# FFN fast-product set-up: PSUM priming of the accumulation banks, stage-0 weight-total banks, and the tensor engine's waits before the first products of a step

A Trainium2 kernel in raw Bass, reviewed for correctness before it was run.

## The reference

~~~python
import jax, jax.numpy as jnp
from jax import lax
import numpy as np
D_MODEL = 1024
BATCH = 1
SEQ = 512
DEPTH = 2
DEC_BATCH = 1
DEC_SEQ = 64
PAST_LEN = 128
CHUNK = 64
N_META = 16
N_AB = (DEPTH + 1) // 2
N_POOL = DEPTH // 2
A_HEADS = 4
A_DK = 128
A_DV = 128
A_KW = A_HEADS * A_DK
A_VW = A_HEADS * A_DV
B_HEADS = 4
B_DH = 128
B_QW = B_HEADS * B_DH
IDX_HEADS = 4
IDX_DIM = 64
TOPK_MAX = 256
Q_BLOCK = 128
MIX_W = A_VW + B_QW
IN_SPLITS = (A_KW, A_KW, A_VW, A_VW, B_QW, B_DH, B_DH, IDX_HEADS * IDX_DIM, IDX_DIM, IDX_HEADS)
IN_COLS = sum(IN_SPLITS)
ROPE_THETA = 500000.0
ROT_FRAC = 4
POOL_WINDOWS = (2, 4, 8, 16)
POOL_GROUP = D_MODEL // len(POOL_WINDOWS)
POOL_HIST = max(POOL_WINDOWS) - 1
D_FF = 2816
RMS_EPS = 1e-6
NEG_BIG = -1e30
kernel_name = 'hybrid_streaming_hgrn2_dsa_pool_step'
def rms_norm(x, g):
    xf = x.astype(jnp.float32)
    y = xf * lax.rsqrt(jnp.mean(xf * xf, axis=-1, keepdims=True) + RMS_EPS)
    return (y * g.astype(jnp.float32)).astype(x.dtype)
def swiglu(u, wg, wu, wd):
    return (jax.nn.silu(u @ wg) * (u @ wu)) @ wd
def rope_partial(x, pos):
    d = x.shape[-1]
    r = d // ROT_FRAC
    half = r // 2
    inv = ROPE_THETA ** (-jnp.arange(half, dtype=jnp.float32) / half)
    ang = pos.astype(jnp.float32)[:, None] * inv[None, :]
    cos = jnp.cos(ang)[None, :, None, :]
    sin = jnp.sin(ang)[None, :, None, :]
    xf = x.astype(jnp.float32)
    x1, x2, rest = xf[..., :half], xf[..., half:r], xf[..., r:]
    return jnp.concatenate([x1 * cos - x2 * sin, x2 * cos + x1 * sin, rest], axis=-1).astype(x.dtype)
def hgrn2_recurrence(q, k, v, log_f, s0):
    B, H, T, _ = q.shape
    nc = -(-T // CHUNK)
    pad = nc * CHUNK - T
    def blk(a):
        a = jnp.pad(a, ((0, 0), (0, 0), (0, pad), (0, 0)))
        return a.reshape(B, H, nc, CHUNK, a.shape[-1]).transpose(2, 0, 1, 3, 4)
    causal = jnp.tril(jnp.ones((CHUNK, CHUNK), dtype=bool))[:, :, None]
    def step(s, inp):
        qc, kc, vc, gc = inp
        b = jnp.cumsum(gc, axis=2)
        o_inter = jnp.einsum('bhtk,bhkv->bhtv', qc * jnp.exp(b), s)
        diff = b[:, :, :, None, :] - b[:, :, None, :, :]
        decay = jnp.where(causal, jnp.exp(jnp.where(causal, diff, 0.0)), 0.0)
        att = jnp.einsum('bhtk,bhsk,bhtsk->bhts', qc, kc, decay)
        o = o_inter + jnp.einsum('bhts,bhsv->bhtv', att, vc)
        b_last = b[:, :, -1:, :]
        s_new = jnp.exp(b_last[:, :, 0, :])[..., None] * s + jnp.einsum(
            'bhsk,bhsv->bhkv', kc * jnp.exp(b_last - b), vc)
        return s_new, o
    s_fin, o = lax.scan(step, s0, (blk(q), blk(k), blk(v), blk(log_f)))
    o = o.transpose(1, 2, 0, 3, 4).reshape(B, H, nc * CHUNK, -1)[:, :, :T]
    return o, s_fin
def dsa_attend(q, k, v, qi, ki, wi, q_chunk, k_chunk, topk):
    B, Tq, H, Dh = q.shape
    qb = min(Q_BLOCK, Tq)
    nb = -(-Tq // qb)
    pad = nb * qb - Tq
    def blocks(a):
        a = jnp.pad(a, [(0, 0), (0, pad)] + [(0, 0)] * (a.ndim - 2))
        return a.reshape((B, nb, qb) + a.shape[2:]).swapaxes(0, 1)
    qc_blocks = jnp.pad(q_chunk, (0, pad), mode='edge').reshape(nb, qb)
    kif = ki.astype(jnp.float32)
    def one(args):
        q_b, qi_b, wi_b, qc_b = args
        sc = jnp.einsum('bqhd,bkd->bqhk', qi_b.astype(jnp.float32), kif) * (IDX_DIM ** -0.5)
        score = jnp.einsum('bqhk,bqh->bqk', jax.nn.relu(sc), wi_b.astype(jnp.float32))
        adm = k_chunk[None, :] <= qc_b[:, None]
        score = jnp.where(adm[None], score, NEG_BIG)
        _, top_idx = lax.top_k(score, topk)
        valid = jnp.take_along_axis(jnp.broadcast_to(adm[None], score.shape), top_idx, axis=-1)
        kg = jax.vmap(lambda kb, ib: kb[ib])(k, top_idx)
        vg = jax.vmap(lambda vb, ib: vb[ib])(v, top_idx)
        s = jnp.einsum('bqhd,bqnd->bqhn', q_b.astype(jnp.float32), kg.astype(jnp.float32)) * (Dh ** -0.5)
        s = jnp.where(valid[:, :, None, :], s, NEG_BIG)
        p = jax.nn.softmax(s, axis=-1)
        return jnp.einsum('bqhn,bqnd->bqhd', p, vg.astype(jnp.float32)).astype(q.dtype)
    out = lax.map(one, (blocks(q), blocks(qi), blocks(wi), qc_blocks))
    return out.swapaxes(0, 1).reshape(B, nb * qb, H, Dh)[:, :Tq]
def ab_mixer(u, pos, q_chunk, past_k, past_v, past_ki, past_chunk, s0,
             w_in, w_out, lb, o_gain, q_gain, k_gain, topk):
    B, T, _ = u.shape
    z = u @ w_in
    split_at = [int(c) for c in np.cumsum(IN_SPLITS)[:-1]]
    aq, af, ai, ag, bq, bk, bv, bqi, bki, bw = jnp.split(z, split_at, axis=-1)
    qa = jax.nn.silu(aq.astype(jnp.float32)).reshape(B, T, A_HEADS, A_DK).transpose(0, 2, 1, 3)
    zf = af.astype(jnp.float32).reshape(B, T, A_HEADS, A_DK).transpose(0, 2, 1, 3)
    lb_h = lb.reshape(A_HEADS, 1, A_DK)
    lb_pos = lb_h > 0
    lb_safe = jnp.where(lb_pos, lb_h, 0.5)
    log_f = jnp.where(lb_pos,
                      jnp.logaddexp(jnp.log(lb_safe), jnp.log1p(-lb_safe) + jax.nn.log_sigmoid(zf)),
                      jax.nn.log_sigmoid(zf))
    ka = (1.0 - lb_h) * jax.nn.sigmoid(-zf)
    va = ai.astype(jnp.float32).reshape(B, T, A_HEADS, A_DV).transpose(0, 2, 1, 3)
    oa, s_fin = hgrn2_recurrence(qa, ka, va, log_f, s0.astype(jnp.float32))
    oa = oa.transpose(0, 2, 1, 3)
    oa = oa * lax.rsqrt(jnp.mean(oa * oa, axis=-1, keepdims=True) + RMS_EPS)
    oa = oa.reshape(B, T, A_VW) * o_gain.astype(jnp.float32) * jax.nn.sigmoid(ag.astype(jnp.float32))
    q = rope_partial(rms_norm(bq.reshape(B, T, B_HEADS, B_DH), q_gain), pos)
    k_new = rope_partial(rms_norm(bk.reshape(B, T, 1, B_DH), k_gain), pos)[:, :, 0]
    v_new = bv
    qi = rope_partial(bqi.reshape(B, T, IDX_HEADS, IDX_DIM), pos)
    ki_new = rope_partial(bki.reshape(B, T, 1, IDX_DIM), pos)[:, :, 0]
    wi = bw * (IDX_HEADS ** -0.5)
    k_all = jnp.concatenate([past_k.astype(k_new.dtype), k_new], axis=1)
    v_all = jnp.concatenate([past_v.astype(v_new.dtype), v_new], axis=1)
    ki_all = jnp.concatenate([past_ki.astype(ki_new.dtype), ki_new], axis=1)
    k_chunk = jnp.concatenate([past_chunk, q_chunk])
    ob = dsa_attend(q, k_all, v_all, qi, ki_all, wi, q_chunk, k_chunk, topk)
    merged = jnp.concatenate([oa.astype(u.dtype), ob.reshape(B, T, B_QW)], axis=-1)
    return merged @ w_out, k_new, v_new, ki_new, s_fin.astype(s0.dtype)
def pool_mixer(u, hist, pos, w_grp, scale):
    B, T, D = u.shape
    ue = jnp.concatenate([hist.astype(u.dtype), u], axis=1).astype(jnp.float32)
    cs = jnp.cumsum(ue, axis=1)
    cs = jnp.concatenate([jnp.zeros((B, 1, D), jnp.float32), cs], axis=1)
    end = cs[:, POOL_HIST + 1:]
    uf = ue[:, POOL_HIST:]
    outs = []
    for g, w in enumerate(POOL_WINDOWS):
        sl = slice(g * POOL_GROUP, (g + 1) * POOL_GROUP)
        start = cs[:, POOL_HIST + 1 - w: POOL_HIST + 1 - w + T, sl]
        cnt = jnp.minimum(w, pos + 1).astype(jnp.float32)[None, :, None]
        mean = (end[..., sl] - start) / cnt
        outs.append(jnp.einsum('btc,cd->btd', mean - uf[..., sl], w_grp[g].astype(jnp.float32)))
    y = jnp.concatenate(outs, axis=-1) * scale.astype(jnp.float32)
    return y.astype(u.dtype), ue[:, -POOL_HIST:].astype(u.dtype)
def setup_inputs(seed: int = 0) -> dict:
    key = jax.random.key(seed)
    ks = jax.random.split(key, 25)
    f32 = jnp.float32
    def nrm(k, shape, scale=1.0):
        return jax.random.normal(k, shape, f32) * scale
    def gain(k, shape):
        return 1.0 + 0.05 * jax.random.normal(k, shape, f32)
    return {
        'x_prompt': nrm(ks[0], (BATCH, SEQ, D_MODEL)),
        'x_sample': nrm(ks[1], (DEC_BATCH, DEC_SEQ, D_MODEL)),
        'cache_k': nrm(ks[2], (N_AB, DEC_BATCH, PAST_LEN, B_DH)),
        'cache_v': nrm(ks[3], (N_AB, DEC_BATCH, PAST_LEN, B_DH)),
        'cache_ki': nrm(ks[4], (N_AB, DEC_BATCH, PAST_LEN, IDX_DIM)),
        'state_hgrn': nrm(ks[5], (N_AB, DEC_BATCH, A_HEADS, A_DK, A_DV), 0.5),
        'state_pool': nrm(ks[6], (N_POOL, DEC_BATCH, POOL_HIST, D_MODEL)),
        'meta_tokens': nrm(ks[7], (N_META, D_MODEL)),
        'norm_ffn1': gain(ks[8], (DEPTH, D_MODEL)),
        'ffn1_wg': nrm(ks[9], (DEPTH, D_MODEL, D_FF), D_MODEL ** -0.5),
        'ffn1_wu': nrm(ks[10], (DEPTH, D_MODEL, D_FF), D_MODEL ** -0.5),
        'ffn1_wd': nrm(ks[11], (DEPTH, D_FF, D_MODEL), D_FF ** -0.5),
        'norm_mix': gain(ks[12], (DEPTH, D_MODEL)),
        'norm_ffn2': gain(ks[13], (DEPTH, D_MODEL)),
        'ffn2_wg': nrm(ks[14], (DEPTH, D_MODEL, D_FF), D_MODEL ** -0.5),
        'ffn2_wu': nrm(ks[15], (DEPTH, D_MODEL, D_FF), D_MODEL ** -0.5),
        'ffn2_wd': nrm(ks[16], (DEPTH, D_FF, D_MODEL), D_FF ** -0.5),
        'ab_w_in': nrm(ks[17], (N_AB, D_MODEL, IN_COLS), D_MODEL ** -0.5),
        'ab_w_out': nrm(ks[18], (N_AB, MIX_W, D_MODEL), MIX_W ** -0.5),
        'hgrn_lb_logits': nrm(ks[19], (N_AB, A_KW), 0.5),
        'hgrn_out_norm': gain(ks[20], (N_AB, A_VW)),
        'attn_q_norm': gain(ks[21], (N_AB, B_DH)),
        'attn_k_norm': gain(ks[22], (N_AB, B_DH)),
        'pool_w': nrm(ks[23], (N_POOL, len(POOL_WINDOWS), POOL_GROUP, POOL_GROUP), POOL_GROUP ** -0.5),
        'pool_scale': gain(ks[24], (N_POOL, D_MODEL)),
    }
def reference(x_prompt, x_sample, cache_k, cache_v, cache_ki, state_hgrn, state_pool,
              meta_tokens, norm_ffn1, ffn1_wg, ffn1_wu, ffn1_wd, norm_mix, norm_ffn2,
              ffn2_wg, ffn2_wu, ffn2_wd, ab_w_in, ab_w_out, hgrn_lb_logits, hgrn_out_norm,
              attn_q_norm, attn_k_norm, pool_w, pool_scale):
    Bp, Sp, D = x_prompt.shape
    Bs, Ts, _ = x_sample.shape
    P = cache_k.shape[2]
    hp = jnp.concatenate([jnp.broadcast_to(meta_tokens.astype(x_prompt.dtype)[None], (Bp, N_META, D)), x_prompt], axis=1)
    Tp = hp.shape[1]
    pos_p = jnp.arange(Tp, dtype=jnp.int32)
    chunk_p = jnp.where(pos_p < N_META, -1, (pos_p - N_META) // CHUNK)
    pos_s = P + jnp.arange(Ts, dtype=jnp.int32)
    chunk_s = pos_s // CHUNK
    past_chunk = jnp.arange(P, dtype=jnp.int32) // CHUNK
    topk_p = min(TOPK_MAX, Sp // 4)
    topk_s = min(TOPK_MAX, (P + Ts) // 4)
    empty_kv = jnp.zeros((Bp, 0, B_DH), hp.dtype)
    empty_ki = jnp.zeros((Bp, 0, IDX_DIM), hp.dtype)
    empty_c = jnp.zeros((0,), jnp.int32)
    s0_p = jnp.zeros((Bp, A_HEADS, A_DK, A_DV), jnp.float32)
    hist_p = jnp.zeros((Bp, POOL_HIST, D), hp.dtype)
    lb_soft = jax.nn.softmax(hgrn_lb_logits.astype(jnp.float32), axis=0)
    lb_all = jnp.cumsum(lb_soft, axis=0) - lb_soft[0]
    kp_l, vp_l, kip_l, sp_l, pp_l = [], [], [], [], []
    ks_l, vs_l, kis_l, ss_l, ps_l = [], [], [], [], []
    hs = x_sample
    for l in range(DEPTH):
        hp = hp + 0.5 * swiglu(rms_norm(hp, norm_ffn1[l]), ffn1_wg[l], ffn1_wu[l], ffn1_wd[l])
        hs = hs + 0.5 * swiglu(rms_norm(hs, norm_ffn1[l]), ffn1_wg[l], ffn1_wu[l], ffn1_wd[l])
        up = rms_norm(hp, norm_mix[l])
        us = rms_norm(hs, norm_mix[l])
        j = l // 2
        if l % 2 == 0:
            mp, kp, vp, kip, sp = ab_mixer(up, pos_p, chunk_p, empty_kv, empty_kv, empty_ki, empty_c, s0_p,
                                           ab_w_in[j], ab_w_out[j], lb_all[j], hgrn_out_norm[j],
                                           attn_q_norm[j], attn_k_norm[j], topk_p)
            ms, ks, vs, kis, ss = ab_mixer(us, pos_s, chunk_s, cache_k[j], cache_v[j], cache_ki[j], past_chunk,
                                           state_hgrn[j], ab_w_in[j], ab_w_out[j], lb_all[j], hgrn_out_norm[j],
                                           attn_q_norm[j], attn_k_norm[j], topk_s)
            kp_l.append(kp); vp_l.append(vp); kip_l.append(kip); sp_l.append(sp)
            ks_l.append(ks); vs_l.append(vs); kis_l.append(kis); ss_l.append(ss)
        else:
            mp, pp = pool_mixer(up, hist_p, pos_p, pool_w[j], pool_scale[j])
            ms, ps = pool_mixer(us, state_pool[j], pos_s, pool_w[j], pool_scale[j])
            pp_l.append(pp); ps_l.append(ps)
        hp = hp + mp
        hs = hs + ms
        hp = hp + 0.5 * swiglu(rms_norm(hp, norm_ffn2[l]), ffn2_wg[l], ffn2_wu[l], ffn2_wd[l])
        hs = hs + 0.5 * swiglu(rms_norm(hs, norm_ffn2[l]), ffn2_wg[l], ffn2_wu[l], ffn2_wd[l])
    y_prompt = hp[:, N_META:]
    return (y_prompt, hs,
            jnp.stack(kp_l), jnp.stack(vp_l), jnp.stack(kip_l), jnp.stack(sp_l), jnp.stack(pp_l),
            jnp.stack(ks_l), jnp.stack(vs_l), jnp.stack(kis_l), jnp.stack(ss_l), jnp.stack(ps_l))
_drawn_inputs = setup_inputs
def setup_inputs(seed=0):
    import zlib
    import numpy as np
    out = dict(_drawn_inputs(seed))
    spreads = {}
    factors = {'state_hgrn': 6.342,
     'hgrn_out_norm': 3.187,
     'attn_q_norm': 8.0,
     'norm_ffn2': 3.29,
     'pool_scale': 4.641}
    for name, (base, spread) in spreads.items():
        noise = np.random.default_rng([zlib.crc32(name.encode()), seed]).standard_normal(out[name].shape)
        drawn = base * np.exp(spread * noise) if base else spread * noise
        out[name] = __import__('jax').numpy.asarray(drawn.astype(out[name].dtype))
    for name, factor in factors.items():
        out[name] = (out[name] * factor).astype(out[name].dtype)
    return out
~~~

## The kernel before

This version gave wrong values:

~~~text
output 0 (1, 512, 1024): relative error 2.815e-01 (under 2e-2 is asked for); farthest at (0, 270, 897): 1.381026268005371 for -12.81417179107666
output 1 (1, 64, 1024): relative error 3.322e-01 (under 2e-2 is asked for); farthest at (0, 6, 539): 7.332273483276367 for -11.265535354614258
output 2 (1, 1, 528, 128): relative error 8.525e-02 (under 2e-2 is asked for); farthest at (0, 0, 320, 117): 0.2802521884441376 for -0.28594261407852173
output 3 (1, 1, 528, 128): relative error 8.408e-02 (under 2e-2 is asked for); farthest at (0, 0, 497, 91): -0.24218708276748657 for -0.7671983242034912
output 4 (1, 1, 528, 64): relative error 8.389e-02 (under 2e-2 is asked for); farthest at (0, 0, 378, 45): -1.5868432521820068 for -1.1559810638427734
output 5 (1, 1, 4, 128, 128): relative error 7.093e-02 (under 2e-2 is asked for); farthest at (0, 0, 0, 41, 32): -1.2226039171218872 for -0.9526234865188599
output 6 (1, 1, 15, 1024): relative error 2.682e-01 (under 2e-2 is asked for); farthest at (0, 0, 9, 148): 1.6047453880310059 for -0.22218838334083557
output 7 (1, 1, 64, 128): relative error 9.035e-02 (under 2e-2 is asked for); farthest at (0, 0, 24, 103): -1.113076090812683 for -1.57137930393219
output 8 (1, 1, 64, 128): relative error 9.153e-02 (under 2e-2 is asked for); farthest at (0, 0, 13, 59): -0.29802098870277405 for -0.721328616142273
output 9 (1, 1, 64, 64): relative error 8.933e-02 (under 2e-2 is asked for); farthest at (0, 0, 39, 23): -1.2582652568817139 for -0.8485344648361206
[cut]
~~~

Parts that the change does not touch are left out, as marked.

~~~python
from contextlib import ExitStack
import numpy as np
import concourse.bass as bass
from concourse import mybir
F32 = mybir.dt.float32
F16 = mybir.dt.float16
BF16 = mybir.dt.bfloat16
U32 = mybir.dt.uint32
AXIS_X = mybir.AxisListType.X
ACT = mybir.ActivationFunctionType
ALU = mybir.AluOpType
P = 128
D_MODEL, D_FF = 1024, 2816
SEQ, N_META, N_SAMPLE, PAST = 512, 16, 64, 128
N_PROMPT = SEQ + N_META
MAIN = 512
TAIL = N_PROMPT - MAIN
NT = N_PROMPT + N_SAMPLE
HALF = NT // 2
SMP0, TAIL0 = MAIN, MAIN + N_SAMPLE
DC = D_MODEL // P
FC = D_FF // P
HEADS, DH = 4, 128
IDX_HEADS, IDX_DIM = 4, 64
TOPK, TOPK_SAMPLE = SEQ // 4, (PAST + N_SAMPLE) // 4
CHUNK = 64
RMS_EPS = 1e-6
NEG_BIG = -1e30
TAKEN = -3e38
PAD_TOP = 3e38
ROPE_THETA = 500000.0
POOL_WINDOWS = (2, 4, 8, 16)
POOL_HIST = 15
FFN_UNITS = FC + DC
IN_UNITS = 20
OUT_UNITS = DC
UP_W, DN_W = 2 * DC * P, FC * P
QW = DC // 2 * P
STEP_W, MIX_W = 4 * QW, 7 * QW
WSLOT = 8 * QW
PAIRS = FC // 2
HEAD = 12
HEAD_PAIRS = HEAD // 2
FAST = "P1", "P5", "P6", "P2", "P7", "P3", "P4"
FIRST = "P1", "P2", "P5", "P3", "P6", "P7", "P4"
PRODUCTS = {"P1": (0, 0, 0), "P2": (1, 1, 0), "P5": (3, 2, 2), "P3": (6, 3, 2),
            "P6": (4, 4, 1), "P7": (5, 5, 1), "P4": (2, 6, 1)}
BEGINS = "P1", "P5"
EXPONENT = 0x7F800000
TINY = 2.0 ** -100
TINY_ROOT = 2.0 ** -70
VW = DH + IDX_HEADS
TILES = 5
ROWS = [P, P, P, P, N_SAMPLE + TAIL]
WIDTH = [144, 272, 400, 528, 528]
LEVELS = [64, 32, 16, 8, 4, 2, 1]
PASSES = [(kind, hp, h) for hp in range(2) for kind, h in [("level", h) for h in LEVELS] + [("diag", 0)]] + \
         [(kind, hp, 0) for kind in ("k", "q") for hp in range(2)]
DECAYS = [x for x in PASSES if x[0] != "diag"]
SEGMENTS = [(i * P, P) for i in range(4)] + [(SMP0, N_SAMPLE), (TAIL0, TAIL)]
FFN_OF_STAGE = {0: 0, 2: 1, 3: 2, 5: 3}
# ... lines 62 to 67 left out
def build(nc, d):
    with ExitStack() as ctx:
        def sb(name, shape, dt=F32):
            return ctx.enter_context(nc.sbuf_tensor(name, shape, dt))
        def sem(name):
            return ctx.enter_context(nc.semaphore(name))
        resid = sb("resid", [P, DC, NT])
        BIG = 42240
        big = sb("big", [P, BIG])
        XOP = 7 * (DC // 2) * HALF
# ... lines 78 to 94 left out
        square = work[:, 0:2 * NT].rearrange("p (b n) -> p b n", b=2)
        square_sum = sb("square_sum", [P, TILES * P])
        norm_work = work[:, 2 * NT:4 * NT]
        root, rnorm = norm_work[:, 0:NT], norm_work[:, NT:2 * NT]
        o_diag = (norm_work[:, 0:TILES * P], work[:, 0:TILES * P])
        diag = norm_work[:, 0:TILES * P].rearrange("p (t n) -> p t n", t=TILES)
        act_out = sb("act_out", [P, 2, NT])
        ones = sb("ones", [P, P])
        ones16 = sb("ones16", [P, P], BF16)
        ident = sb("ident", [P, P])
        eps = sb("eps", [P, 1])
        gains = sb("gains", [P, 6, DC])
        ARENA = BIG - PREP0
# ... lines 108 to 110 left out
        HN = (FC + 2) * NT
        hid_half = arena[:, 0:HN].rearrange("p (s n) -> p s n", n=HALF)
        hid = arena[:, 0:HN].rearrange("p (s n) -> p s n", n=NT)
        hid16 = arena[:, 0:HN].bitcast(F16).rearrange("p (s a n) -> p s a n", a=2, n=NT)
        xf = arena[:, HN - DC * NT:HN].rearrange("p (c n) -> p c n", c=DC)
        tf = arena[:, HN - 2 * DC * NT:HN - DC * NT].rearrange("p (q c n) -> p q c n", q=4, c=DC // 2)
        hid_pair = arena[:, 0:HN].rearrange("p (s h n) -> p s h n", h=2, n=HALF)
        tmp = arena[:, HN:HN + 4 * HALF].rearrange("p (b q n) -> p b q n", b=2, q=2)
        assert HN + 4 * HALF <= W16_0
        act4 = act_out[:, :, :].rearrange("p b (h n) -> p (b h) n", h=2)
        top = [0]
# ... lines 122 to 151 left out
        att = take(TILES * MAIN).rearrange("p (t h n) -> p t h n", t=TILES, h=HEADS)
        relu_sc = att.rearrange("p t h n -> p (t h n)")[:, 0:2 * 528].rearrange("p (b n) -> p b n", b=2)
        cache = take(3 * P).rearrange("p (c n) -> p c n", c=3)
        score = spare_a[:, 0:TILES * 528].rearrange("p (t n) -> p t n", t=TILES)
        w_vw = score.rearrange("p t n -> p (t n)")[:, 0:DC * VW].rearrange("p (c n) -> p c n", c=DC)
        vb = spare_a[:, TILES * 528:TILES * 528 + TILES * DH].rearrange("p (t n) -> p t n", t=TILES)
        v_tail = spare_a[:, TILES * 528 + TILES * DH:TILES * 528 + TILES * DH + DH]
        ropes = spare_b[0][:, 0:2 * NT].rearrange("p (b n) -> p b n", b=2)
        adm = spare_b[0][:, 2 * NT:2 * NT + 144]
        perms = spare_b[0][:, 2 * NT + 144:2 * NT + 144 + 2 * P].rearrange("p (c n) -> p c n", c=2)
        mask_bits = sb("mask_bits", [P, 8, P])
        masks = mask_bits[:].bitcast(mybir.dt.uint32)
        smalls = sb("smalls", [P, 256])
        wi = smalls[:, 0:20].rearrange("p (t h) -> p t h", t=TILES)
        rq = smalls[:, 20:40].rearrange("p (t h) -> p t h", t=TILES)
        lb_in, lb, lb_free, lb_ln, lb_on, lb_shift, lb_e = (smalls[:, 40 + 4 * i:44 + 4 * i] for i in range(7))
        cgain = smalls[:, 68:76]
        e_last = smalls[:, 76:100].rearrange("p (h s) -> p h s", h=HEADS)
        max8 = smalls[:, 100:108]
        mx, nbias, psumv, pinv = ([smalls[:, i:i + 4], smalls[:, j:j + 4]]
                                  for i, j in ((108, 202), (112, 206), (116, 210), (120, 214)))
        rqs = smalls[:, 124:144].rearrange("p (t h) -> p t h", t=TILES)
        pscale = smalls[:, 144:152]
        o_root, o_rnorm = smalls[:, 162:182], smalls[:, 182:202]
        root_tok, rnorm_tok = smalls[:, 152:157], smalls[:, 157:162]
        top[0] = 0
        UE = 2 * POOL_HIST + NT
        PP0, PS0 = POOL_HIST, 2 * POOL_HIST + N_PROMPT
        ue = take(DC * UE).rearrange("p (c n) -> p c n", c=DC)
        sums = take(DC * UE).rearrange("p (c n) -> p c n", c=DC)
        sums2 = take(DC * UE).rearrange("p (c n) -> p c n", c=DC)
        assert top[0] <= W16_0
        pooled = normed
        POOL_SHARE = (1, 2)
        w_pool = spare_a[:, 0:2048].rearrange("p (g k m n) -> p g k m n", g=4, k=2, m=2)
        inv_cnt = spare_a[:, 2048:2112].rearrange("p (g n) -> p g n", g=4)
        ps = ctx.enter_context(nc.psum_tensor("ps", [P, 8, 512], F32))
        psf = ps[:, :, :].rearrange("p b n -> p (b n)")
        rnorm_all = psf[:, 6 * 512:6 * 512 + NT]
        junk = [work.bitcast(F16)[:, 0:DN_W], xop.rearrange("p a q c n -> p (a q c n)")[:, 0:DN_W]]
        hall = [ps[:, 7, 304 + part:305 + part] for part in range(2)]
        gall = ps[:, 7, 8:14]
        def wall(stage, u, b, step):
            if isinstance(u, int) and u < 2:
                bank = {0: 4 + b, 2: 3, 3: 7 - 4 * b, 5: 7 - 4 * b}[stage]
            elif step or isinstance(u, int) and u == FC:
                bank = 7 - b
            else:
                bank = 7 - 4 * b
            return ps[:, bank, 300 + b:301 + b]
        def top_half(ap):
            return ap.bitcast(BF16)[:, 1:2]
        def state(i):
            return states_lo[:, i] if i < 3 else states_hi[:, i - 3]
        consts_in, ident_in = sem("consts_in"), sem("ident_in")
        resid_in = [sem("resid_in%d" % i) for i in range(4)]
        gains_in = sem("gains_in")
        weights_in = [sem("weights_in0"), sem("weights_in1")]
        unit_done = sem("unit_done")
        gmax_done, gall_done, gscale_done = sem("gmax_done"), sem("gall_done"), sem("gscale_done")
        wall_done = sem("wall_done")
        wexp_done, wdown_done = sem("wexp_done"), sem("wdown_done")
        wscale_done = sem("wscale_done")
        wback_done = sem("wback_done")
        whigh_done = sem("whigh_done")
        wlow_done = sem("wlow_done")
        hpart_done, hmax_done, hall_done, hscale_done = sem("hpart_done"), sem("hmax_done"), sem("hall_done"), sem("hscale_done")
        rpart_done = sem("rpart_done")
        part_mm = sem("part_mm")
        hhigh_done, hlow_done = sem("hhigh_done"), sem("hlow_done")
        x_scaled, x_mixed, x_mixed4 = sem("x_scaled"), sem("x_mixed"), sem("x_mixed4")
        x_high, x_low, x_low4 = sem("x_high"), sem("x_low"), sem("x_low4")
        rows_done, mix_done, whigh1_done = sem("rows_done"), sem("mix_done"), sem("whigh1_done")
        wlow1_done = sem("wlow1_done")
        prod_done = [sem("prod_done%d" % b) for b in range(2)]
        p1_done = [sem("p1_done%d" % b) for b in range(2)]
        p5_done = [sem("p5_done%d" % b) for b in range(2)]
        u2_done = [sem("u2_done%d" % b) for b in range(2)]
        c12_done = [sem("c12_done%d" % b) for b in range(2)]
        c22_done = [sem("c22_done%d" % b) for b in range(2)]
        silu1_done, hid1_done = sem("silu1_done"), sem("hid1_done")
        silu2_done, hid2_done = sem("silu2_done"), sem("hid2_done")
        ones_set = sem("ones_set")
        hid_done = sem("hid_done")
        silu_done = sem("silu_done")
        resid_done = sem("resid_done")
        square_done = sem("square_done")
        sumsq_zero = sem("sumsq_zero")
        sumsq_done = sem("sumsq_done")
# ... lines 241 to 258 left out
        def _(sync):
# ... lines 260 to 274 left out
            def load_ffn(f, first=True):
                if first:
                    load_first(f)
                with sync.Fori(1, PAIRS) as i:
                    for b in range(2):
                        sync.wait_ge(wlow1_done, 2 * i + b - 1 + f * FC)
                        sync.wait_ge(mix_done, 2 * i + b - 1 + f * FC)
                        load(d["w_up"][f], 2 * i + b, b, STEP_W)
# ... lines 283 to 304 left out
        def _(pool):
# ... lines 306 to 328 left out
            def mix_x(f):
                for k in range(2):
                    cs = slice(2 * k, 2 * k + 2)
                    pool.wait_ge(x_mixed, 6 * f + 2 + k + 1)
                    g.tensor_tensor(tf[:, 3, cs], xf[:, 4 + 2 * k:6 + 2 * k, 0:HALF], tf[:, 1, cs], ALU.subtract) \
                        .then_inc(x_mixed4, 1)
                for k in range(2):
# ... lines 336 to 436 left out
        def _(act):
# ... lines 438 to 443 left out
            def halves(bank):
                return ps[:, bank:bank + 2, 0:HALF]
            def split(ap):
                return ap.rearrange("p (b n) -> p b n", b=2)
# ... lines 448 to 498 left out
            def seed_p1(f, i, b, order):
                product_of(f, i, b, order, "P1")
                if later(f, i):
                    act.wait_ge(hid2_done if b else silu2_done, i + PAIRS * f)
                a.activation(ps[:, 3 * b + 1, 0:HALF], ps[:, 3 * b, 0:HALF], ACT.Copy).then_inc(p1_done[b], 1)
            def keep_p5(f, i, b, order):
                product_of(f, i, b, order, "P5")
                if later(f, i):
                    act.wait_ge(hid_done if b else silu_done, i + PAIRS * f)
                a.activation(tmp[:, b, 1], ps[:, 3 * b + 2, 0:HALF], ACT.Copy).then_inc(p5_done[b], 1)
            def keep_u2(f, i, b, order):
                product_of(f, i, b, order, "P6")
                if later(f, i):
                    act.wait_ge(hid_done if b else silu_done, i + PAIRS * f)
                a.activation(tmp[:, b, 0], ps[:, 3 * b + 1, 0:HALF], ACT.Copy).then_inc(u2_done[b], 1)
            def silu_first(f, i, order):
                act.wait_ge(wback_done, 2 * i + f * FFN_UNITS + 1)
                product_of(f, i, 0, order, "P2")
                if later(f, i):
                    act.wait_ge(hid1_done, i + PAIRS * f)
                a.activation(act4[:, 0], ps[:, 0, 0:HALF], ACT.Silu, scale=wback[:, 0:1]).then_inc(silu1_done, 1)
            def silu_second(f, i, order):
                act.wait_ge(wback_done, 2 * i + f * FFN_UNITS + 1)
                product_of(f, i, 0, order, "P4")
                if later(f, i):
                    act.wait_ge(hid2_done, i + PAIRS * f)
                a.activation(act4[:, 2], ps[:, 1, 0:HALF], ACT.Silu, scale=wback[:, 0:1]).then_inc(silu2_done, 1)
            def silu_rest(f, i):
                act.wait_ge(c22_done[0], i + PAIRS * f + 1)
# ... lines 528 to 536 left out
            X_FROM = [xf[:, 0:4, 0:HALF], xf[:, 4:8, 0:HALF], tf[:, 0], xf[:, 4:8, HALF:NT], tf[:, 1], tf[:, 2], tf[:, 3]]
            X_READY = [(x_scaled, 16, 0), (x_scaled, 16, 4), (x_mixed, 6, 0), (x_scaled, 16, 12), (x_mixed, 6, 2),
# ... lines 539 to 652 left out
            U = DONE0[1] + 2
# ... lines 654 to 694 left out
            link(a.activation(gate_a, gate_a, ACT.Exp, scale=-1.0))
            a.activation(gate_a, gate_a, ACT.Ln, bias=ones[:, 0:1]).then_inc(s["gate_l1"], 1)
            def proj(n, dst, h, func):
                act.wait_ge(unit_done, U + n + 1)
# ... lines 699 to 806 left out
        def _(dve):
# ... lines 808 to 813 left out
            def halves(bank):
                return ps[:, bank:bank + 2, 0:HALF]
            def split(ap):
                return ap.rearrange("p (b n) -> p b n", b=2)
            def norm(stage, write=None, ahead=None):
# ... lines 819 to 823 left out
                v.tensor_tensor(diag, ident[:].rearrange("p (a n) -> p a n", a=1).to_broadcast([P, TILES, P]),
                                rnorm_tok.rearrange("p (t a) -> p t a", a=1).to_broadcast([P, TILES, P]),
                                ALU.mult).then_inc(diag_done, 1)
                v.memset(square_sum[:], 0.0).then_inc(sumsq_zero, 1)
                if ahead:
                    ahead()
# ... lines 830 to 839 left out
            X_FROM = [xf[:, 0:4, 0:HALF], xf[:, 4:8, 0:HALF], tf[:, 0], xf[:, 4:8, HALF:NT], tf[:, 1], tf[:, 2]]
            def x_operands(stage):
                f = FFN_OF_STAGE[stage]
                def scale_x(c, h):
                    cols = slice(h * HALF, (h + 1) * HALF)
                    v.scalar_tensor_tensor(xf[:, c, cols], resid[:, c, cols], gains16[:, stage, c:c + 1],
                                           rnorm_all[:, cols], ALU.mult, ALU.mult).then_inc(x_scaled, 1)
# ... lines 847 to 850 left out
                def mix(t, k):
                    lo, hi = slice(2 * k, 2 * k + 2), slice(4 + 2 * k, 6 + 2 * k)
                    dve.wait_ge(x_scaled, 16 * f + (10 + 2 * k if t == 0 else 14 + 2 * k))
                    if t == 1:
                        dve.wait_ge(x_mixed, 6 * f + k + 1)
                    left = xf[:, lo, HALF:NT] if t == 0 else xf[:, hi, HALF:NT]
                    right = xf[:, lo, 0:HALF] if t == 0 else tf[:, 0, lo] if t == 1 else xf[:, lo, HALF:NT]
                    v.tensor_tensor(tf[:, t, lo], left, right, ALU.subtract).then_inc(x_mixed, 1)
                for c in range(4):
# ... lines 860 to 889 left out
            def add_one(base, c, b):
                dve.wait_ge(square_done, c + base + 1)
                dve.wait_ge(sumsq_done, c + base)
                v.tensor_tensor(square_sum[:, 0:NT], square_sum[:, 0:NT], square[:, b, :], ALU.add).then_inc(sumsq_done, 1)
            def add_squares(base, i, b):
                add_one(base, i + b, b)
# ... lines 896 to 921 left out
            def step_low1(stage, u, b):
                dve.wait_ge(whigh1_done, u + FFN_OF_STAGE[stage] * FC + 1)
                v.scalar_tensor_tensor(w16[:, b, 1, 0:3 * QW], wslot[:, b, QW:STEP_W], wscale[:, b:b + 1],
                                       w16[:, b, 0, 0:3 * QW], ALU.mult, ALU.subtract).then_inc(wlow1_done, 1)
            def step_low2(stage, u, b):
                dve.wait_ge(whigh_done, u + FFN_OF_STAGE[stage] * FFN_UNITS + 1)
# ... lines 928 to 939 left out
            def sum_c22(f, i, b, order):
                dve.wait_ge(prod_done[b], 7 * i + 7 * PAIRS * f + order.index("P7") + 1)
                dve.wait_ge(p5_done[b], i + PAIRS * f + 1)
                v.tensor_tensor(tmp[:, b, 1], ps[:, 3 * b + 1, 0:HALF], tmp[:, b, 1], ALU.add).then_inc(c22_done[b], 1)
            def sum_c12(f, i, b, order):
                dve.wait_ge(prod_done[b], 7 * i + 7 * PAIRS * f + order.index("P3") + 1)
                dve.wait_ge(u2_done[b], i + PAIRS * f + 1)
                v.tensor_tensor(tmp[:, b, 0], ps[:, 3 * b + 2, 0:HALF], tmp[:, b, 0], ALU.add).then_inc(c12_done[b], 1)
            def hidden_first(f, i, order):
                dve.wait_ge(silu1_done, i + PAIRS * f + 1)
                dve.wait_ge(prod_done[1], 7 * i + 7 * PAIRS * f + order.index("P2") + 1)
                dve.wait_ge(wback_done, 2 * i + f * FFN_UNITS + 2)
                h = hid_half[:, bass.ds(4 * i + 4, 1), :].rearrange("p a n -> p (a n)")
                v.scalar_tensor_tensor(h, ps[:, 3, 0:HALF], wback[:, 1:2], act4[:, 0], ALU.mult, ALU.mult) \
                    .then_inc(hid1_done, 1)
            def hidden_second(f, i):
                dve.wait_ge(silu2_done, i + PAIRS * f + 1)
                dve.wait_ge(prod_done[1], 7 * i + 7 * PAIRS * f + 7)
                dve.wait_ge(wback_done, 2 * i + f * FFN_UNITS + 2)
                h = hid_half[:, bass.ds(4 * i + 6, 1), :].rearrange("p a n -> p (a n)")
                v.scalar_tensor_tensor(h, ps[:, 4, 0:HALF], wback[:, 1:2], act4[:, 2], ALU.mult, ALU.mult) \
                    .then_inc(hid2_done, 1)
            def hidden_rest(f, i):
# ... lines 963 to 967 left out
            def hidden_pair_max(f, i):
                dve.wait_ge(hid1_done, i + PAIRS * f + 1)
                dve.wait_ge(hid2_done, i + PAIRS * f + 1)
                dve.wait_ge(hid_done, i + PAIRS * f + 1)
                v.tensor_reduce(hmax[:, bass.ds(i, 1)], hid_half[:, bass.ds(4 * i + 4, 4), :].rearrange("p a n -> p (a n)"),
                                AXIS_X, ALU.max, apply_absolute_value=True).then_inc(hpart_done, 1)
            def ffn(stage, next_stage=None, last=False):
# ... lines 975 to 993 left out
                def turn(i, head=(), after_max=None):
# ... lines 995 to 997 left out
                    hidden_rest(f, i - 1)
                    dve.wait_ge(hid1_done, i + PAIRS * f)
                    dve.wait_ge(hid2_done, i + PAIRS * f)
                    dve.wait_ge(hid_done, i + PAIRS * f)
# ... lines 1002 to 1097 left out
                if next_stage:
                    dve.wait_ge(resid_done, DC * stage + DC + 2)
                    weight_back(next_stage, 1, 1, inv_x[:, next_stage:next_stage + 1])
                    step_low1(next_stage, 1, 1)
            v.memset(ones[:], 1.0).then_inc(ones_set, 1)
            v.memset(ones16[:], 1.0).then_inc(ones_set, 1)
            v.memset(eps[:], RMS_EPS).then_inc(ones_set, 1)
            v.memset(square_sum[:], 0.0).then_inc(ones_set, 1)
            v.memset(act_out[:, 0, 1:2], 0.0).then_inc(resid_done, 2)
            v.memset(act_out[:, 0, 2:3], 0.0).then_inc(wlow_done, 2)
# ... lines 1108 to 1110 left out
            for c in range(DC):
                dve.wait_ge(square_done, c + 1)
                if c:
                    dve.wait_ge(sumsq_done, c)
                v.tensor_tensor(square_sum[:, 0:NT], square_sum[:, 0:NT], square[:, c % 2, :], ALU.add).then_inc(sumsq_done, 1)
            dve.wait_ge(gall_done, 1)
            link(v.tensor_scalar(gexp.bitcast(U32), gall.bitcast(U32), EXPONENT, None, ALU.bitwise_and))
# ... lines 1118 to 1189 left out
            for n in range(5):
                if n == 4:
                    dve.wait_ge(s["gate_logf"], 1)
                    for h in range(HEADS):
                        for lo, w in SEGMENTS:
                            last = v.tensor_tensor_scan(zf[:, h, lo:lo + w], ones[:, 0:w], zf[:, h, lo:lo + w], 0.0, ALU.mult,
                                                        ALU.add)
                    last.then_inc(s["scan_done"], 1)
# ... lines 1198 to 1368 left out
        def _(pe):
# ... lines 1370 to 1372 left out
            def sum_squares(stage):
                pe.wait_ge(sumsq_done, DC * (stage + 1))
                for t in range(TILES):
                    last = mm(ps[:, 2, t:t + 1], square_sum[:, t * P:(t + 1) * P], ones[:, 0:1], start=True, stop=True)
                last.then_inc(sumall_done, 1)
                if stage:
# ... lines 1379 to 1382 left out
                pe.wait_ge(rows_done, u + FFN_OF_STAGE[stage] * FFN_UNITS + 1)
                row_total(wall(stage, u, b, step), wmax[:, b:b + 1], wall_done)
            def hidden_total(f, part):
                pe.wait_ge(hmax_done, 2 * f + part + 1)
                row_total(hall[part], hmax_part[:, part:part + 1], hall_done)
            def spread(stage):
                pe.wait_ge(diag_done, stage + 1)
                for lo, n in ((0, MAIN), (MAIN, NT - MAIN)):
                    last = mm(rnorm_all[:, lo:lo + n], ones[:], norm_work[:, lo:lo + n], start=True, stop=True)
                last.then_inc(spread_done, 1)
            def product(bank, w, x, k, n):
                for hf in range(2):
                    last = mm(ps[:, bank + hf, 0:HALF], w, x[:, hf * HALF:(hf + 1) * HALF], start=(k == 0),
                              stop=(k == n - 1))
                return last
            def product_part(bank, w, x, start, stop):
                for hf in range(2):
                    last = mm(ps[:, bank + hf, 0:HALF], w, x[:, hf * HALF:(hf + 1) * HALF], start=start, stop=stop)
                return last
            def product16(bank, w_high, w_low, x_high, x_low, k, n):
                product_part(bank, w_high, x_high, k == 0, False)
                product_part(bank, w_high, x_low, False, False)
                return product_part(bank, w_low, x_high, False, k == n - 1)
            def product_step(b, name, signal, first=False, x_waits=None):
                q, x, at = PRODUCTS[name]
                w = w16[:, b, :, q * QW:(q + 1) * QW].rearrange("p a (c n) -> p a c n", c=DC // 2)
                out = ps[:, 3 * b + at, 0:HALF]
                for c in range(DC // 2):
                    start = c == 0 and name in BEGINS
                    if x_waits and c % 2 == 0:
                        pe.wait_ge(x_high, x_waits[0] + c // 2)
                    mm(out, w[:, 0, c], xop[:, 0, x, c], start=start, stop=False, skip_group_check=True)
                    mm(out, w[:, 1, c], xop[:, 0, x, c], start=False, stop=False, skip_group_check=True)
                    if x_waits and c % 2 == 0:
                        pe.wait_ge(x_waits[1], x_waits[2] + c // 2)
                    last = mm(out, w[:, 0, c], xop[:, 1, x, c], start=False,
                              stop=(c == DC // 2 - 1), skip_group_check=True)
                last.then_inc(signal, 1)
            def ffn(stage, next_stage=None, last_stage=False):
                f = FFN_OF_STAGE[stage]
                n0 = f * FFN_UNITS
                def ready(i, b, name):
                    at = i + PAIRS * f
                    if name == "P1":
                        pe.wait_ge(wlow_done, 2 * i + b + n0 + 2 + 1)
                    first_pair = isinstance(i, int) and i == 0
                    if name == "P1" and not first_pair:
                        pe.wait_ge(hid1_done if b else silu1_done, at)
                    if name == "P5" and not first_pair:
                        pe.wait_ge(c12_done[b], at)
                    if name in ("P2", "P6"):
                        pe.wait_ge(p1_done[b], at + 1)
                    if name == "P3":
                        pe.wait_ge(p5_done[b], at + 1)
                    if name == "P7":
                        pe.wait_ge(u2_done[b], at + 1)
                    if name == "P4":
                        pe.wait_ge(c22_done[b], at + 1)
                def first_step(b, name):
                    ready(0, b, name)
                    x = PRODUCTS[name][1]
                    low, at = (x_low, 12 * f + 2 * x + 1) if x < 6 else (x_low4, 2 * f + 1)
                    product_step(b, name, prod_done[b], x_waits=(14 * f + 2 * x + 1, low, at))
                def pair(i, hidden=None, last=False):
                    for b in range(2):
                        for name in FAST:
                            if last and b == 1 and name == "P5":
                                unit_total(stage, FC, 0)
                            if name == "P4" and not last:
                                unit_total(stage, 2 * i + 2 + b, b)
                                if hidden is not None and b == 1:
                                    pe.wait_ge(wexp_done, 2 * i + 2 + n0 + 1)
                                    hidden_total(f, hidden)
                            ready(i, b, name)
                            product_step(b, name, prod_done[b])
                for b, name in ((0, "P1"), (1, "P1"), (0, "P2"), (1, "P2"), (0, "P5"), (1, "P5"), (0, "P3"), (0, "P6"),
                                (1, "P3"), (0, "P7"), (1, "P6"), (0, "P4"), (1, "P7"), (1, "P4")):
                    if name == "P6" and b == 0:
                        unit_total(stage, 2, 0)
                    first_step(b, name)
                unit_total(stage, 3, 1)
                with pe.Fori(1, HEAD_PAIRS) as i:
                    pair(i)
                pair(HEAD_PAIRS, hidden=0)
                pe.wait_ge(hscale_done, 2 * f + 1)
                with pe.Fori(HEAD_PAIRS + 1, PAIRS - 1) as i:
                    pair(i)
                pair(PAIRS - 1, last=True)
                def down(i, b, follow=False, last=False):
                    u = 2 * i + b + FC
                    pe.wait_ge(wlow_done, u + n0 + 2 + 1)
                    pe.wait_ge(resid_done, 2 * i + b + DC * stage + 1)
                    w = w16[:, b, :, 0:DN_W].rearrange("p a (c n) -> p a c n", c=FC)
                    if follow:
                        pe.wait_ge(silu1_done, PAIRS * (f + 1))
                        pe.wait_ge(silu2_done, PAIRS * (f + 1))
                    for c in range(FC):
                        if follow:
                            if c == 5:
                                hidden_total(f, 1)
                            pe.wait_ge(hlow_done, FC * f + c + 1)
                        if c == 3 and follow:
                            pe.wait_ge(hid1_done, PAIRS * (f + 1))
                        if c == 3 and not last:
                            unit_total(stage, u + 1, 1 - b, step=False)
                        if c == 3 and last and next_stage:
                            unit_total(next_stage, 0, 0)
                        if c == HEAD and (next_stage or not last):
                            pe.wait_ge(wexp_done, u + n0 + 2)
                        if c == FC - 4 and last and next_stage:
                            pe.wait_ge(resid_done, 2 * i + b + DC * stage + 2)
                            unit_total(next_stage, 1, 1)
                        bank, k, n = (4 * b, c, HEAD) if c < HEAD else (4 * b + 2, c - HEAD, FC - HEAD)
                        last_mm = product16(bank, w[:, 0, c, :], w[:, 1, c, :], hid16[:, c, 0], hid16[:, c, 1], k, n)
                        if c == HEAD - 1:
                            last_mm.then_inc(part_mm, 1)
                    last_mm.then_inc(unit_done, 1)
                for b in range(2):
                    down(0, b, follow=(b == 0))
                with pe.Fori(1, DC // 2 - 1) as i:
                    for b in range(2):
                        down(i, b)
                for b in range(2):
                    down(DC // 2 - 1, b, last=(b == 1))
                if not last_stage:
                    sum_squares(stage + 1)
            pe.wait_ge(ones_set, 4)
            pe.wait_ge(ident_in, 16)
            for bank in (1, 4):
                for lo in range(0, HALF, P):
                    n = min(P, HALF - lo)
                    mm(ps[:, bank, lo:lo + n], ones[:], ones[:, 0:n], start=True, stop=True)
            mm(ps[:, 7, 0:2], ones[:], ones[:, 0:2], start=True, stop=True).then_inc(unit_done, 2)
            pe.wait_ge(gmax_done, 1)
            mm(gall, ones[:], gmax, start=True, stop=True).then_inc(gall_done, 1)
            sum_squares(0)
            unit_total(0, 0, 0)
            spread(0)
            unit_total(0, 1, 1)
            ffn(0)
            U = LOAD0[1]
            x = normed
            def cols(t):
                return slice(t * P, t * P + ROWS[t])
            def in_unit(n):
                arrived(U + n, n % 2)
                if 2 <= n < 8:
                    pe.wait_ge(s["qk_sq" if 5 <= n else "raw_evac"], n - 4 if 5 <= n else n - 1 if n < 5 else 0)
                w = wslot[:, n % 2, 0:DC * P].rearrange("p (c n) -> p c n", c=DC)
                for c in range(DC):
                    if n == 0:
                        pe.wait_ge(normed_done, c + 1)
                    last = product(2 * (n % 2), w[:, c, :], x[:, c, :], c, DC)
                last.then_inc(unit_done, 1)
            def exchange(table, src, bank, signal):
                last = product(bank, perms[:, table, :], src, 0, 1)
                last.then_inc(signal, 1)
            in_unit(0)
            pe.wait_ge(s["vw_in"], 16)
            for t in range(TILES):
                if t >= 2:
                    pe.wait_ge(s["vw_evac"], t - 1)
                for c in range(DC):
                    last = mm(ps[0:ROWS[t], 4 + t % 2, 0:VW], x[:, c, cols(t)], w_vw[:, c, :], start=(c == 0),
                              stop=(c == DC - 1))
                last.then_inc(s["vw_mm"], 1)
            pe.wait_ge(consts_in, 16 * 7)
            for n, src in enumerate((kit, qit[:, 0], qit[:, 1])):
                if n:
                    in_unit(n)
                    pe.wait_ge(s["raw_evac"], n)
                    if n >= 2:
                        pe.wait_ge(s["rope_done"], n - 1)
                    exchange(0, (kit, qit[:, 0])[n - 1], 6, s["perm_mm"])
            pe.wait_ge(s["ai_in"], 16)
            for t in range(TILES):
                pe.wait_ge(s["vw_evac"], TILES)
# ... lines 1560 to 1591 left out
            for n in range(4, 8):
# ... lines 1593 to 1597 left out
                if n == 4:
                    product(6, ones[:], square[:, 0, :], 0, 1).then_inc(s["ksum_mm"], 1)
                else:
                    head_square_sums(mm, ps, square, ones, n - 5, s)
            pe.wait_ge(s["qk_sq"], 5)
            for n in range(8, IN_UNITS):
# ... lines 1604 to 1608 left out
                if n == 8:
                    head_square_sums(mm, ps, square, ones, 3, s)
                if n >= 15:
                    pe.wait_ge(s["k_normed"], 1)
# ... lines 1613 to 1678 left out
            for h in range(HEADS):
# ... lines 1680 to 1683 left out
                for t in range(TILES):
                    last = mm(ps[0:ROWS[t], 0, 4 * t + h:4 * t + h + 1], square[:, h % 2, t * P:t * P + ROWS[t]],
                              ones[:, 0:1], start=True, stop=True)
                last.then_inc(s["osum_mm"], 1)
            for h in range(HEADS):
# ... lines 1689 to 1694 left out
                for lo, n in ((0, MAIN), (MAIN, NT - MAIN)):
                    last = mm(psf[:, at + lo:at + lo + n], ones[:], o_diag[h % 2][:, lo:lo + n], start=True, stop=True)
                last.then_inc(s["ospread_mm"], 1)
            def logits(t, heads):
# ... lines 1699 to 1775 left out
            for t in range(TILES):
                mm(ps[:, 2, t:t + 1], square_sum[:, t * P:(t + 1) * P], ones[:, 0:1], start=(t == 0), stop=False)
            def add_column_sums(c):
                pe.wait_ge(square_done, c + 5 * DC + 1)
                for t in reversed(range(TILES)):
                    last = mm(ps[0:ROWS[t], 2, t:t + 1], square[:, c % 2, t * P:t * P + ROWS[t]], ones[:, 0:1],
                              start=False, stop=(c == DC - 1 and t == 0))
                last.then_inc(sumsq_done, 1)
                if c == DC - 1:
                    last = mm(ps[0:1, 3, 0:1], ones[:, 0:1], ones[:, 0:1], start=True, stop=True)
                    last.then_inc(sumall_done, 1)
            pe.wait_ge(s["pool_in"], 48)
# ... lines 1788 to 1801 left out
POOL_BANKS = (0, 4, 6)
LEVEL_PASSES = [x for x in PASSES if x[0] in ("level", "diag")]
def key_chunks(t):
# ... lines 1805 to 1807 left out
    return [(P, k, [(0, ROWS[4])]) for k in range(0, MAIN, P)] + [(TAIL, MAIN, [(0, ROWS[4])])]
def head_square_sums(mm, ps, square, ones, h, s):
    for t in range(TILES):
        last = mm(ps[0:ROWS[t], 4, 4 * t + h:4 * t + h + 1], square[:, (h + 1) % 2, t * P:t * P + ROWS[t]],
                  ones[:, 0:1], start=True, stop=True)
    last.then_inc(s["qsum_mm"], 1)
def token_order():
    return np.r_[0:MAIN, TAIL0:NT], np.arange(SMP0, TAIL0)
def rope_tables(dim, heads_in_chunk):
# ... lines 1817 to 1822 left out
    ang = (pos[None, :] * inv[:, None]).astype(np.float32).astype(np.float64)
    cos, sin = np.ones((dim, NT)), np.zeros((dim, NT))
    cos[:half] = cos[half:2 * half] = np.cos(ang)
    sin[:half], sin[half:2 * half] = -np.sin(ang), np.sin(ang)
    table = np.stack([np.tile(cos, (heads_in_chunk, 1)), np.tile(sin, (heads_in_chunk, 1))], 1)
# ... lines 1828 to 1857 left out
_OUTS = {"y": (P, DC, NT), "k": (P, NT), "v": (P, TILES, DH), "ki": (IDX_DIM, NT), "hgrn_p": (P, HEADS * DH),
         "hgrn_s": (P, HEADS * DH), "pool_p": (P, DC, POOL_HIST), "pool_s": (P, DC, POOL_HIST)}
def kernel(**inputs):
# ... lines 1861 to 1891 left out
    d = {k: nc.dram_tensor("in_" + k, v.shape, mybir.dt.from_np(v.dtype), kind="ExternalInput").ap()
         for k, v in arrays.items()}
    d |= {k: nc.dram_tensor("out_" + k, v, F32, kind="ExternalOutput").ap() for k, v in _OUTS.items()}
# ... lines 1895 to 1915 left out
~~~

## The change

The seven-product FFN scheme has ScalarE copy P1 into banks 1 and 4, and P6, P7 and P4 then add to it without a `start`, so every column of those banks must already count as written. The change primes each bank with one matmul of full `HALF` width over the zeroed `square_sum`, and moves the stage-0 weight totals from banks 4 and 5 to banks 3 and 5 so that they do not clear the primed bits. It also lets P1 start once the first three weight blocks are split (`wlow1_done`) and leaves the wait for the remaining blocks (`wlow_done`) to P5.

~~~diff
--- before.py
+++ after.py
@@ -192,9 +192,9 @@
         hall = [ps[:, 7, 304 + part:305 + part] for part in range(2)]
         gall = ps[:, 7, 8:14]
         def wall(stage, u, b, step):
             if isinstance(u, int) and u < 2:
-                bank = {0: 4 + b, 2: 3, 3: 7 - 4 * b, 5: 7 - 4 * b}[stage]
+                bank = {0: 3 + 2 * b, 2: 3, 3: 7 - 4 * b, 5: 7 - 4 * b}[stage]
             elif step or isinstance(u, int) and u == FC:
                 bank = 7 - b
             else:
                 bank = 7 - 4 * b
@@ -1423,8 +1423,10 @@
                 n0 = f * FFN_UNITS
                 def ready(i, b, name):
                     at = i + PAIRS * f
                     if name == "P1":
+                        pe.wait_ge(wlow1_done, 2 * i + b + f * FC + 1)
+                    if name == "P5":
                         pe.wait_ge(wlow_done, 2 * i + b + n0 + 2 + 1)
                     first_pair = isinstance(i, int) and i == 0
                     if name == "P1" and not first_pair:
                         pe.wait_ge(hid1_done if b else silu1_done, at)
@@ -1482,8 +1484,10 @@
                                 hidden_total(f, 1)
                             pe.wait_ge(hlow_done, FC * f + c + 1)
                         if c == 3 and follow:
                             pe.wait_ge(hid1_done, PAIRS * (f + 1))
+                        if c == 3 and follow:
+                            pe.wait_ge(hid1_done, PAIRS * (f + 1))
                         if c == 3 and not last:
                             unit_total(stage, u + 1, 1 - b, step=False)
                         if c == 3 and last and next_stage:
                             unit_total(next_stage, 0, 0)
@@ -1511,8 +1515,10 @@
             for bank in (1, 4):
                 for lo in range(0, HALF, P):
                     n = min(P, HALF - lo)
                     mm(ps[:, bank, lo:lo + n], ones[:], ones[:, 0:n], start=True, stop=True)
+            for bank in (1, 4):
+                mm(ps[:, bank, 0:HALF], ones[:], square_sum[:, 0:HALF], start=True, stop=True)
             mm(ps[:, 7, 0:2], ones[:], ones[:, 0:2], start=True, stop=True).then_inc(unit_done, 2)
             pe.wait_ge(gmax_done, 1)
             mm(gall, ones[:], gmax, start=True, stop=True).then_inc(gall_done, 1)
             sum_squares(0)
~~~

## The check

The check is the build for the chip, then a run in the instruction-level simulator with its race detector on. The run must end, and the outputs must be finite and agree with the reference within bounds. The ways it can end:

A. it passes
B. a data race: two accesses to the same memory (SBUF, PSUM or DRAM) that nothing orders, a PSUM bank conflict among them
C. a semaphore race: a wait that different increments can meet, or an increment or clear that is not ordered with a wait and can change what the wait sees
D. deadlock or hang: instructions wait on each other for ever, whether the build finds the cycle, the simulator stops, or the run times out
E. NaN or inf turns up in an output or on the way
F. wrong values: finite, but they differ from the reference by more than the check allows
G. a read of memory that was never written or still holds another tile's data, or an access out of bounds
H. the build refuses the kernel: no space, an operand or instruction that the hardware rules do not allow, or a check of the builder such as low-precision accumulation
I. the chip stops the program with an error

## The review, before the run

**Written-bits.** P6, P7 and P4 write bank `3*b + 1` with `start=False`, on top of the seed from `seed_p1`. The Trainium skill's PSUM page says a starting matmul clears the bits of the whole 2 KiB bank in the quadrants it writes.
- The old loop over `lo` = 0, 128, 256 therefore left bits only on columns 256:296.
- The old stage-0 wall in bank 4, if `row_total` starts its group, cleared that bank again.
- The new `mm(ps[:, bank, 0:HALF], ones[:], square_sum[:, 0:HALF], start=True, stop=True)` sets all 296 columns, and `3 + 2 * b` puts the walls in banks 3 and 5.
- Banks 3 and 5 are opened by P1 and P5 of b=1, both in `BEGINS`, so clearing them is harmless.

Later FFNs: `down` rewrites banks 0, 1, 4 and 5 over `0:HALF`, which primes stage 3. `POOL_BANKS` (0, 4, 6) appears to do the same for stage 5. Stage 2 follows the mixer, whose last writes to banks 1 and 4 are not shown. That leaves a moderate risk of wrong values.

**Stage-0 wall banks.** DVE's use of the unit 0 total in bank 3 precedes `step_low1` for unit 1. P1 of b=1, the next writer of bank 3, waits for that. P5 of b=1 on bank 5 waits for `wlow_done` of unit 1. `sum_squares(0)` uses bank 2 and `spread(0)` uses banks 6 and 7. Safe.

**P1's earlier start.** `wlow1_done` rises once per step unit, 22 per FFN, with no base. Sync's wait `2 * i + b - 1 + f * FC` agrees with that count. P1 waits for `2 * i + b + f * FC + 1`, the right count.
- `step_low1` covers blocks 0 to 2, which are P1 (0), P2 (1) and P4 (2).
- Blocks 3 to 6 belong to P5, P6, P7 and P3. P5 precedes the other three for each b, in `FAST` and in the first pair's list.
- Bank reuse is still guarded by `hid1_done if b else silu1_done`. In the first pair, `x_waits` still precedes the first matmul.
- The PE's waits are only relaxed, so no cycle is added.

**Repeated wait.** The second `pe.wait_ge(hid1_done, PAIRS * (f + 1))` duplicates the first. It is harmless.

**`square_sum` as the priming operand.** This is the new SBUF access. The memset is the fourth `ones_set` increment and the PE waits `ones_set, 4`, so the read after write is ordered.

The other direction is the problem. DVE soon overwrites the same bytes with `v.tensor_tensor(square_sum[:, 0:NT], square_sum[:, 0:NT], square[:, c % 2, :], ALU.add)`. Columns 0:296 are read by two PE matmuls and written by DVE.

For c=0 the visible gate is `dve.wait_ge(square_done, 1)`, which is ScalarE squaring a loaded residual chunk. For c≥1 DVE also waits on its own `sumsq_done`. Neither shows a dependence on the PE.

The PE's signals after the priming do not close it in the visible code:
- `unit_done` += 2 has no visible DVE wait before the loop.
- `gall_done` is awaited by DVE only after all eight adds.
- `sum_squares(0)` makes the PE wait for DVE, the wrong direction.

The PE also waits for the `ident_in` DMA before it starts, and runs six `ones` matmuls first, so its read can easily fall after the first add. The numbers would survive, since those data are overwritten by the seed, but the read and the write remain unordered. The old priming used `ones`, never rewritten in the code shown, and had no such hazard. Only a PE-dependent wait in the three hidden DVE lines before the loop, or in the hidden ScalarE prologue, could close it, and nothing shown called for one before this change.

This deserves the least trust: a write-after-read race on `square_sum` at start-up.

**Shapes.** The moving operand is 296 columns of fp32, within one bank, from a 640-column tensor. Fine.

Chances: A 0.21, B 0.60, C 0.02, D 0.02, E 0.01, F 0.11, G 0.01, H 0.01, I 0.01.

Forecast: B

## The result

The version failed with a data race.

~~~text
RaceCondition: Single-core race (core 0)
WRITE(square_sum) without proper synchronization with prior op READ(square_sum) which is PE instruction #8, but this WRITE is only synchronized with PE instructions through #0.
Prior Instruction I-8232 :  PE Matmult out=[dt.float32@ps_set+2048:[[4096, 128], [1, 296]]] in=[dt.float32@square_sum_set:[[640, 128], [1, 296]], dt.float32@ones_set:[[128, 128], [1, 128]]] start_tensor_calc=True stop_tensor_calc=True tile_size=(128, 128) tile_position=(0, 0) 
Current Instruction I-3841 : DVE TensorTensor wait:S[square_done]>=1 out=[dt.float32@square_sum_set:[[640, 128], [1, 592]]] in=[dt.float32@square_sum_set:[[640, 128], [1, 592]], dt.float32@work_set:[[2368, 128], [1, 592]]] op=AluOpType.add  update:S[sumsq_done]++1
~~~

## The repair

A later version passed the same check. Against the failing version:

~~~diff
--- before.py
+++ after.py
@@ -1479,20 +1479,18 @@
                         pe.wait_ge(silu1_done, PAIRS * (f + 1))
                         pe.wait_ge(silu2_done, PAIRS * (f + 1))
                     for c in range(FC):
                         if follow:
                             if c == 5:
                                 hidden_total(f, 1)
                             pe.wait_ge(hlow_done, FC * f + c + 1)
                         if c == 3 and follow:
                             pe.wait_ge(hid1_done, PAIRS * (f + 1))
-                        if c == 3 and follow:
-                            pe.wait_ge(hid1_done, PAIRS * (f + 1))
                         if c == 3 and not last:
                             unit_total(stage, u + 1, 1 - b, step=False)
                         if c == 3 and last and next_stage:
                             unit_total(next_stage, 0, 0)
                         if c == HEAD and (next_stage or not last):
                             pe.wait_ge(wexp_done, u + n0 + 2)
                         if c == FC - 4 and last and next_stage:
                             pe.wait_ge(resid_done, 2 * i + b + DC * stage + 2)
                             unit_total(next_stage, 1, 1)
@@ -1507,23 +1505,19 @@
                     for b in range(2):
                         down(i, b)
                 for b in range(2):
                     down(DC // 2 - 1, b, last=(b == 1))
                 if not last_stage:
                     sum_squares(stage + 1)
             pe.wait_ge(ones_set, 4)
             pe.wait_ge(ident_in, 16)
             for bank in (1, 4):
-                for lo in range(0, HALF, P):
-                    n = min(P, HALF - lo)
-                    mm(ps[:, bank, lo:lo + n], ones[:], ones[:, 0:n], start=True, stop=True)
-            for bank in (1, 4):
-                mm(ps[:, bank, 0:HALF], ones[:], square_sum[:, 0:HALF], start=True, stop=True)
+                mm(ps[:, bank, 0:HALF], ones[:], ones[:, 0:1].to_broadcast([P, HALF]), start=True, stop=True)
             mm(ps[:, 7, 0:2], ones[:], ones[:, 0:2], start=True, stop=True).then_inc(unit_done, 2)
             pe.wait_ge(gmax_done, 1)
             mm(gall, ones[:], gmax, start=True, stop=True).then_inc(gall_done, 1)
             sum_squares(0)
             unit_total(0, 0, 0)
             spread(0)
             unit_total(0, 1, 1)
             ffn(0)
             U = LOAD0[1]
~~~

## Which parts matter

Each of these was run through the same check:

- only the part of the repair at lines 1488 to 1489 (from `if c == 3 and follow:`) of the failing version: failed with a data race, as before
- only the part of the repair at lines 1516 to 1520 (from `for lo in range(0, HALF, P):`) of the failing version: passed the check

## Why

The fault is the operand of the new priming matmul: `mm(ps[:, bank, 0:HALF], ones[:], square_sum[:, 0:HALF], start=True, stop=True)`. It makes the tensor engine read 296 columns of `square_sum`, a buffer that the vector engine rewrites soon afterwards.

One direction is ordered. `v.memset(square_sum[:], 0.0).then_inc(ones_set, 1)` is the fourth increment of `ones_set`, and the PE first runs `pe.wait_ge(ones_set, 4)`. The matmul therefore reads bytes that were already zeroed.

The other direction is not ordered. After its start-up memsets, DVE reaches the loop that holds `v.tensor_tensor(square_sum[:, 0:NT], square_sum[:, 0:NT], square[:, c % 2, :], ALU.add)`. At c = 0 its only wait shown is `dve.wait_ge(square_done, c + 1)`, and the tool prints it as `wait:S[square_done]>=1`. Nothing on that path passes through the priming matmuls.

The PE's next increment after them is `unit_done` by 2. DVE's wait on `gall_done` comes after the whole loop. `sum_squares(0)` makes the PE wait for DVE, which is the wrong direction.

The tool's two instructions match this.
- The prior read writes `ps_set+2048`. The steps printed count elements (a partition of `ps` is 8 × 512 = 4096), and with the offset in the same unit 2048 / 512 is bank 4, the second trip of `for bank in (1, 4)`. The number #8 fits that: six `ones` matmuls and the bank 1 matmul come first. It reads 296 columns of `square_sum_set`.
- The current write covers 592 columns (`NT` = 528 + 64) with `op=AluOpType.add` and `update:S[sumsq_done]++1`. This is the c = 0 add.
- DVE is "only synchronized with PE instructions through #0", while the read is #8.

The bank 1 matmul reads the same columns, so the same reasoning covers it, though the tool reported only this pair.

The repair replaces the three-piece loop and the `square_sum` matmul by `mm(ps[:, bank, 0:HALF], ones[:], ones[:, 0:1].to_broadcast([P, HALF]), start=True, stop=True)`. In the code shown, `ones` is written once, by a memset covered by the same `ones_set` wait, and is only read afterwards. No later write is left to order.

This is a cure, since the conflicting access is gone. Priming still works: one starting matmul writes all 296 columns, so no later start in the same bank clears an earlier piece. The bank now holds 128 instead of a sum of zeros. That does not matter, because `seed_p1` overwrites `ps[:, 3 * b + 1, 0:HALF]` before P6, P7 or P4 adds to it.

The runs of parts decide what counts. The priming part alone passed. Dropping the repeated `pe.wait_ge(hid1_done, PAIRS * (f + 1))` alone failed with the race as before, so that repetition has nothing to do with the fault.

Three things stay open.
- Deleting the old loop and changing the operand were run together. By the code only the operand matters, since the old loop reads `ones` alone; separating them was not run.
- Keeping `square_sum` and adding a wait in DVE before its first add on a PE increment after the priming was not run.
- The earlier wrong values went away once full-width priming, the wall bank move and the split P1/P5 waits were all in place. No run shows which of these were needed.

## On a chip

The race is real on a chip, because no semaphore keeps DVE's first add behind the PE's read, but by the code shown it should not change an output. The racing bytes only become priming data in banks 1 and 4, which `seed_p1` overwrites. The Trainium skill's PSUM page says that a matmul's write is what sets the written bits, so the values read do not matter to the priming; no chip run was made.

## The review in hindsight

The review forecast the right letter and the exact pair of accesses. The deciding step was to treat the new operand as a new SBUF reader and to check both directions. It closed memset-to-matmul with `ones_set, 4`, then found that at c = 0 DVE waits only on `square_done`, and rejected each PE signal in turn (`unit_done`, `gall_done`, `sum_squares(0)`). The tool reported that read and that write.

It also judged that the numbers would survive, which the code supports but no run showed, and rightly that the read and the write would still count as unordered. The repeated wait was called harmless, and the run that only removed it failed as before. The moderate risk it left on the bits at stage 2 did not come true: the repaired version passes, and its repair touches nothing there. No real flaw stands out. The remaining chance on a pass hung on start-up lines left out, and the review said so.

## What to carry to other kernels

When a priming or dummy instruction borrows an existing buffer as its operand, it becomes a reader of that buffer. Check what holds back the buffer's next writer as well as what orders its last one. A value that does not matter does not make the access safe for a race detector. Prefer an operand that is written once and never again, such as a constant tile broadcast to the needed width, and still order the read after that one write; here the part of the repair that made this replacement passed the check.
